# A change to a kernel

A Trainium2 kernel in raw Bass. Each change is traced through the code before it is run; then its result is given, and at the end why.

## The inputs

From the reference program:

~~~python
D_MODEL = 2048
BATCH = 1
SEQ = 256
DEPTH = 2
D_MIX = D_MODEL
HEAD_DIM = 128
N_HEADS_A = 8
N_HEADS_B = 8
D_A = N_HEADS_A * HEAD_DIM
D_B = N_HEADS_B * HEAD_DIM
IDX_HEADS = 16
IDX_DIM = 64
TOPK_MAX = 256
Q_BLOCK = 128
RET_CHUNK = 128
N_BUCKETS = 32
MAX_EXACT = 16
MAX_DISTANCE = 128
ROPE_BASE = 10000.0
EPS = 1e-6
IN_SIZES = (D_A, HEAD_DIM, HEAD_DIM, D_A, IDX_HEADS * IDX_DIM, IDX_DIM, IDX_HEADS, D_B, D_B, D_B, D_B)
N_IN = 2 * D_A + 2 * HEAD_DIM + IDX_HEADS * IDX_DIM + IDX_DIM + IDX_HEADS + 4 * D_B
DEPTH_2 = 1
PLE_DIM = 256
D_CONV = D_MODEL // 2
CONV_K = 3
D_REC = D_MODEL // 2
HG_HEAD_DIM = 128
HG_HEADS = D_REC // HG_HEAD_DIM
HG_VDIM = D_REC // HG_HEADS
CHUNK = 64
LB_FLOOR = 1e-30
IN_SPLITS = [D_CONV, D_CONV, D_CONV, D_CONV,
             D_REC, D_REC, D_REC, D_REC,
             D_MODEL, D_MODEL]
IN_COLS = sum(IN_SPLITS)
_drawn_inputs = setup_inputs
def setup_inputs(seed=0):
    out = dict(first_inputs(seed))
    for name, value in second_inputs(seed + 1).items():
        if name != "x":
            out[name + "_2"] = value
    return out
def setup_inputs(seed=0):
    import zlib
    import numpy as np
    out = dict(_drawn_inputs(seed))
    spreads = {}
    factors = {'q_norm_gain': 8.0,
     'k_norm_gain': 8.0,
     'ret_norm_gain': 4.968,
     'norm_mix_g_2': 4.236,
     'hg_norm_g_2': 64.0,
     'ple_norm_g_2': 64.0,
     'final_norm_g_2': 7.743,
     'p_2': 8.0,
     'w_ple_gate_2': 8.0,
     'w_ple_proj_2': 8.0}
    for name, (base, spread) in spreads.items():
        noise = np.random.default_rng([zlib.crc32(name.encode()), seed]).standard_normal(out[name].shape)
        drawn = base * np.exp(spread * noise) if base else spread * noise
        out[name] = __import__('jax').numpy.asarray(drawn.astype(out[name].dtype))
    for name, factor in factors.items():
        out[name] = (out[name] * factor).astype(out[name].dtype)
    return out
~~~

## The kernel

This version passes the check below. Parts that the changes do not touch are left out, as marked.

~~~python
from contextlib import ExitStack, contextmanager
import math
import numpy as np
import concourse.bass as bass
from concourse import mybir
F32 = mybir.dt.float32
F32R = mybir.dt.float32r
BF16 = mybir.dt.bfloat16
I32 = mybir.dt.int32
U8 = mybir.dt.uint8
ALU = mybir.AluOpType
ACT = mybir.ActivationFunctionType
AX = mybir.AxisListType.X
ds = bass.ds
P = 128
D = 2048
S = 256
M = S // P
KT = D // P
DEPTH = 2
HD = 128
# ... lines 22 to 29 left out
CH = 512
# ... lines 31 to 39 left out
VB = KB + DA
# ... lines 41 to 45 left out
C_ID = 0
# ... lines 47 to 67 left out
SPL = 4
# ... lines 69 to 94 left out
        self.eng, self.sem, self.n, self.i, self.per, self.base = eng, sem, start, None, 0, 0
    def next(self, more=1):
        self.n += more
        return self.n + self.base if self.i is None else self.i * self.per + (self.base + self.n)
    def skip(self, n):
        self.n += n
    def ahead(self, n):
        v = self.next(n)
        self.n -= n
        return v
# ... lines 105 to 115 left out
def build(nc, x, c, positions, rel_bias, norm_gain, w_mod, b_mod, w_in, q_norm_gain, k_norm_gain, ret_norm_gain,
# ... lines 117 to 119 left out
    with ctx:
        def sb(name, shape, dt=F32):
            return ctx.enter_context(nc.sbuf_tensor(name, shape, dt))
        def sem(name):
            return ctx.enter_context(nc.semaphore(name))
        xres = sb("xres", [P, M, D])
        ht_hi = sb("ht_hi", [P, KT, S], F32R)
        ht_lo = sb("ht_lo", [P, KT, S], F32R)
        proj = sb("proj", [P, M, 8192])
# ... lines 129 to 139 left out
        xn = sb("xn", [P, 2, M, P])
        ktile = proj[:, 0, N_IN:N_IN + S]
        mb = proj[:, 1, N_IN:N_IN + 384]
        st = sb("st", [P, 64])
# ... lines 144 to 146 left out
        ident = kst[:, C_ID:C_ID + P]
# ... lines 148 to 173 left out
        def v2(n, i=0, k=1):
            return vcol[:, P + V2[n][0] + i:P + V2[n][0] + i + k]
# ... lines 176 to 202 left out
        def level_views(dst, src, levels_of=range(LEVELS)):
# ... lines 204 to 210 left out
        def of_outputs(l):
            return lambda k: (None if k < NH else v2("ret_norm_gain", l * NH + k - NH), None)
        acc = ctx.enter_context(nc.psum_tensor("acc", [P, 2, M, CH], F32))
        tps = ctx.enter_context(nc.psum_tensor("tps", [P, 2, CH], F32))
        sps = ctx.enter_context(nc.psum_tensor("sps", [P, 2, CH], F32))
# ... lines 216 to 229 left out
        split_used = sem("split_used")
        acc_taken = sem("acc_taken")
# ... lines 232 to 260 left out
        rstd_ready = sem("rstd_ready")
        turn_in = sem("turn_in")
        turned = sem("turned")
        turn_hi = sem("turn_hi")
        turn_lo = sem("turn_lo")
        proj_ready = sem("proj_ready")
        x_ready = sem("x_ready")
# ... lines 268 to 331 left out
        p_landed = sem("p_landed")
# ... lines 333 to 349 left out
        REC, GATES = 4096, 8192
        W2_PARTS = [(REC, 2), (REC + 1024, 4), (REC + 3072, 2), (GATES, 8)]
        CG, BG, XA, ZA = 0, 1024, 2048, 3072
        CONV_PAIRS = [(CG, BG), (XA, ZA), (CG + CH, XA + CH), (BG + CH, ZA + CH)]
        def pair_mods(l, k):
            return tuple(tuple(c for c in (0, 1) if k + 2 * t + c in MODS[l]) for t in range(2))
# ... lines 356 to 413 left out
        def _(pe):
# ... lines 415 to 423 left out
            def gemm(turns, halves, group, width=CH, side=None, side_per=None, mods=((), ()), late=None, drain=True,
# ... lines 425 to 486 left out
                mod_n[0] += len(mods[0]) + (turns - 1) * len(mods[1])
                if late is not None and mods[0]:
                    pe.wait_ge(raw_read, lo.ahead(0))
                    mod_sums(late, (mod_n[0] - 1) % 2)
# ... lines 491 to 496 stand in the diff
                        pe.wait_ge(turn_in, t_in.next())
                        pe.wait_ge(turn_lo, t_lo.next())
                        for m in range(M):
                            tr = pe.transpose(tps[:, b, m * P:(m + 1) * P], xn[:, b, m, :], ident)
                        tr.then_inc(turned, 1)
# ... lines 502 to 504 left out
            pe.transpose(tps[:, 0, P:P + NV2], xn[0:NV2, 0, 0, :], ident[0:NV2, 0:NV2]).then_inc(vec_turned, 1)
# ... lines 506 to 513 left out
            def spread_keys(n):
# ... lines 515 to 518 left out
                for e in range(CH // w):
                    at = P * (g0 + e)
# ... lines 521 to 606 left out
            def heads(t, x, first):
# ... lines 608 to 612 left out
                for b in range(2):
# ... lines 614 to 624 left out
                    if x % 8 == 5:
                        pe.wait_ge(probs_ready, prb.next())
                        for n in range(3):
                            tr = pe.transpose(tps[:, b, n * P:(n + 1) * P], lg[:, b, n * P:(n + 1) * P], ident)
# ... lines 629 to 636 left out
            def retention(l, u):
# ... lines 638 to 640 left out
                for b in range(2):
                    h = 2 * p + b
                    if n == 0:
                        pe.wait_ge(rot_done, rd.next())
                        for w, col in enumerate((QB, KB)):
                            for m in range(M):
                                tr = pe.transpose(tps[:, b, w * S + m * P:w * S + (m + 1) * P],
# ... lines 648 to 665 left out
            for l in range(DEPTH):
                pe.wait_ge(mod_taken, m_taken.ahead(1))
                gemm(1, chunk_halves(2), 8, mods=pair_mods(l, 0), **({"turned_x": True} if l == 0 else {"turning": 0}))
                gemm(1, chunk_halves(2), 8, mods=pair_mods(l, 2), side=index_start, drain=False)
                gemm(1, chunk_halves(2), 8, mods=pair_mods(l, 4), side=index, drain=False)
                gemm(1, chunk_halves(2), 8, mods=pair_mods(l, 6), side=lambda t, x, first: gate_and_keys(l, x), drain=False)
                gemm(2, chunk_halves(2), 8, mods=pair_mods(l, 8), late=macc_h, side=heads,
# ... lines 673 to 679 stand in the diff
                wk, hk, hq = wks[w], hks[w], hqs[w]
                pe.wait_ge(hg_x1, hx1.next())
                pe.wait_ge(hg_x2, hx2.next())
# ... lines 683 to 705 left out
            def hgrn(t, x, first):
                g, n, c = 2 * t + x // 8, x % 8, x // 8
                begin = first and x < 8
                if n == 1:
                    pe.wait_ge(hg_in, hin.next())
                    for b in range(2):
                        for m in range(M):
                            tr = pe.transpose(tps[:, 0, b * S + m * P:b * S + (m + 1) * P], xn[:, b, m, :], ident)
# ... lines 714 to 725 left out
            def conv_turn(b, u=True, gate=True):
                pe.wait_ge(cv_in, cin.next())
                pe.wait_ge(cv_y, cy.next())
                for m in range(M):
                    if u:
                        tr = pe.transpose(tps[:, b, m * P:(m + 1) * P], xn[:, b, m, :], ident)
                    if gate:
                        tr = pe.transpose(tps[:, b, S + m * P:S + (m + 1) * P], lgc[:, b, m, :], ident)
# ... lines 734 to 737 left out
            def conv_second(t, x, first):
                if x in (2, 3, 5, 6):
                    conv_turn((2, 3, 5, 6).index(x) % 2, gate=False)
                if 10 <= x < 14:
                    if x == 10:
                        pe.wait_ge(hg_y, 1 + NH)
                    for b in range(2):
                        col = 3072 + (2 * (x - 10) + b) * P
                        pe.wait_ge(cv_y, cy.ahead(1 + b))
                        pe.wait_ge(turn_lo, t_lo.next())
                        for m in range(M):
                            tr = pe.transpose(tps[:, b, m * P:(m + 1) * P], proj[:, m, col:col + P], ident)
                        tr.then_inc(turned, 1)
            def outputs_ready(x):
                if x < 4:
                    pe.wait_ge(turn_lo, t_lo.ahead(2) - 6 + 2 * x)
                else:
                    pe.wait_ge(ya_lo, 2 * x - 6)
            def last_gates(t, x, first):
                if first and (x == 1 or x == 3):
                    pe.wait_ge(turn_lo, t_lo.ahead(2))
                    for b in range(2):
                        conv_turn(b, u=False)
            for col, n in W2_PARTS:
# ... lines 762 to 775 stand in the diff
        def _(act):
            act.sem_inc(acc_taken, 2)
            act.sem_inc(ret_taken, 2)
# ... lines 779 to 785 left out
            act.dma_start(xres[:, :, :], x_rows).then_inc(s_x, 16)
            landed = [Seen(act, s, 16 * 8) for s in raw_landed]
            slot_free = Seen(act, split_used)
            results = Seen(act, split_used, SPL)
            t_out = Seen(act, turned, 2)
# ... lines 791 to 794 left out
            def split(turns, nh, group, width=CH, halves=2, evac=None, side=None, side_per=None, mods=((), ()),
                      prior=None, flush=True, turning=None, scales=None):
                gb = nh // group
                def take(g, b):
                    act.wait_ge(split_used, results.next(group))
                    evac(g, b)
                def body(t, first):
                    own_mods = mods[0] if first else mods[1]
                    for x in range(nh):
                        j = x // halves % RAW
                        if x // 8 in own_mods:
                            j = 2 * j % RAW
                            if x % halves == 0:
                                landed[j + 1].skip(16)
                        if x % halves == 0:
                            act.wait_ge(raw_landed[j], landed[j].next(16))
                        act.wait_ge(split_used, slot_free.next())
                        act.activation(w_hi[:, x % SPL, :, 0:width],
                                       raw[:, j, 2 * (x % halves):2 * (x % halves) + 2, 0:width],
                                       ACT.Copy).then_inc(hi_ready, 1)
                        if turning is not None and first and turning <= 2 * x < 16:
                            for k in (2 * x, 2 * x + 1):
                                turn_tile(k, *(scales(k) if scales else (None, None)))
                        if x % group == min(3, group - 1):
# ... lines 819 to 828 stand in the diff
                if turns > 1:
                    per = {slot_free: nh, results: nh if evac else 0, **(side_per or {})}
                    per.update({s: 16 * nh // (RAW * halves) + 16 * len(mods[1]) for s in landed})
                    with loop(act, turns - 1, per) as i:
                        body(i + 1, False)
                if not evac:
                    results.skip(turns * nh)
                elif flush:
                    take(turns * gb - 1, (turns * gb - 1) % 2)
            def turn_tile(k, scale, bias, in_place=False):
                if in_place:
                    act.activation(ht_hi[:, k, :], xt(k), ACT.Identity, scale=scale, bias=bias).then_inc(turn_hi, 1)
                    return
                act.wait_ge(turned, t_out.next())
# ... lines 843 to 848 stand in the diff
                for m in range(M):
                    act.activation(proj[:, m, at + g * CH:at + (g + 1) * CH], xres[:, m, g * CH:(g + 1) * CH], ACT.Square,
                                   accum_out=st[:, 56 + 4 * m + g:57 + 4 * m + g]).then_inc(squares_ready, 1)
            def row_root():
                act.wait_ge(row_summed, rsum.next())
                act.activation(st[:, 2:4], st[:, 0:2], ACT.Sqrt, bias=eps, scale=1.0 / D).then_inc(root_ready, 1)
            act.wait_ge(vec_turned, 1)
            link(act.activation(vcol[:, :], tps[:, 0, 0:P + NV2], ACT.Copy))
            act.activation(v2("c", 0, KT), v2("c", 0, KT), ACT.Silu).then_inc(vec_ready, 1)
# ... lines 858 to 866 left out
            def scaled_rows():
                act.wait_ge(rstd_ready, 1)
                for m in range(M):
                    for e in range(2):
                        act.activation(xs[:, m, e * 1024:(e + 1) * 1024], xres[:, m, e * 1024:(e + 1) * 1024], ACT.Copy,
                                       scale=st[:, 22 + m:23 + m]).then_inc(xs_ready, 1)
            for n in range(24):
# ... lines 874 to 886 left out
                act.activation(o, o, ACT.Relu, bias=ones, scale=-1.0).then_inc(onehot_ready, 1)
                if n == 16 or n == 17:
                    act.wait_ge(onehot_used, 16)
                    act.activation(bias[:, :, (n - 16) * P:(n - 15) * P],
                                   bias_cols[n - 16].rearrange("p (k h) -> p h k", h=NH), ACT.Copy).then_inc(bias_ready, 1)
            act.wait_ge(onehot_used, 24)
            act.activation(bias[:, :, 2 * P:3 * P], bias_cols[0].rearrange("p (k h) -> p h k", h=NH),
                           ACT.Copy).then_inc(bias_ready, 1)
            act.wait_ge(xt_ready, KT // 2)
            rr, ktn, qtn, dr = (Seen(act, s) for s in (sums_ready, k_turned, qi_turned, dots_ready))
# ... lines 897 to 904 stand in the diff
            for l in range(DEPTH):
                if l:
                    for g in range(4):
                        act.wait_ge(x_ready, xr.next())
                        row_squares(g, D)
# ... lines 910 to 971 left out
                def retention(u):
# ... lines 973 to 977 left out
                    if u % 6 == 2 and u >= 8:
                        for b in range(2):
                            act.wait_ge(ret_out, rout.next())
                            for m in range(M):
                                q = C_QG + m * NH + 2 * (u // 6 - 1) + b
                                r = act.activation(ro[:, b, m, :], sps[:, b, m * P:(m + 1) * P], ACT.Copy,
                                                   scale=kst[:, q:q + 1])
# ... lines 985 to 999 left out
                split(1, 8, 8, width=TAIL, evac=to_proj(TAIL, base=NCH * CH), side=lambda t, x, first: retention(16 + x),
                      prior=(up12, 1))
                def last_pair_and_gates(t, x, first):
                    if first and x == 0:
                        retention(26)
                        act.wait_ge(acc_taken, first_acc + NCH + 1)
                        act.activation(proj[:, :, GB:GB + DA], proj[:, :, GB:GB + DA], ACT.Silu).then_inc(ga_ready, 1)
                    if first and x == 1:
                        retention(27)
                    if first and x == 4:
# ... lines 1010 to 1020 stand in the diff
                act.wait_ge(hg_a, hga.next())
                act.activation(hax, tps[:, 0, 0:P], ACT.Copy).then_inc(hg_axr, 1)
            def hgrn_squares():
                act.wait_ge(hg_o, hgo.next())
                for m in range(M):
                    act.activation(hy[:, m, :], tps[:, 1, S + m * P:S + (m + 1) * P], ACT.Square,
                                   scale=HD ** -0.5, accum_out=st[:, m:m + 1]).then_inc(hg_ss, 1)
# ... lines 1028 to 1031 left out
            def hgrn(t, x, first):
                n, c = x % 8, x // 8
                begin = first and x < 8
# ... lines 1035 to 1040 left out
                if n == 5:
# ... lines 1042 to 1044 left out
                    act.activation(hqs[c], tps[:, 0, 0:S], ACT.Copy).then_inc(hg_sig, 1)
# ... lines 1046 to 1048 left out
            def hgrn_end(t, x, first):
                if x == 0 or x == 8:
                    hgrn_cross()
                if x == 0:
                    hgrn_exp(1)
                if x == 3 or x == 11:
# ... lines 1055 to 1071 stand in the diff
            def conv_in(b):
                act.wait_ge(cv_turned, cvt.next())
                act.activation(ut[:, b, 2:258], tps[:, b, 0:S], ACT.Copy).then_inc(cv_u, 1)
            def conv_first(t, x, first):
# ... lines 1076 to 1085 left out
            def outputs(t, x, first):
# ... lines 1087 to 1089 left out
                if first and x in (2, 3, 6, 7):
                    for k in range(2) if x == 2 else range(2, 4) if x == 3 else range(2 * x - 8, 2 * x - 6):
                        act.wait_ge(cv_y, 2 + (NH if k < 4 else NH - 4 + k + 1))
                        act.activation(ht_hi[:, NH + k, :], yp[:, k, :], ACT.Copy).then_inc(ya_hi, 1)
            def conv_evac(pair):
# ... lines 1095 to 1122 stand in the diff
            row_root()
        @block.vector
        def _(dve):
            dve.sem_inc(raw_read, 8)
            dve.sem_inc(mod_taken, 1)
            dve.sem_inc(turn_lo, 2)
# ... lines 1129 to 1136 left out
                ins.then_inc(dve_link, 1)
                dve.wait_ge(dve_link, linked.next())
            hi = Seen(dve, hi_ready)
# ... lines 1140 to 1146 stand in the diff
                    evac(g, b)
                assert turns <= 2 or not mods[1]
                m_base, take_at = mod_at[0], 3 if late is None else 4
                left = mod_left[0]
                def body(t, first):
                    own_mods, m0 = (mods[0], m_base) if first else (mods[1], m_base + len(mods[0]))
                    for x in range(nh):
# ... lines 1154 to 1158 left out
                        dve.tensor_tensor(w_lo[:, x % SPL, :, 0:width],
                                          raw[:, j, 2 * (x % halves):2 * (x % halves) + 2, 0:width],
                                          w_hi[:, x % SPL, :, 0:width].bitcast(F32), ALU.subtract).then_inc(raw_read, 1)
# ... lines 1162 to 1165 left out
                        if x % halves == 0:
                            m_land[j].skip(16)
                        if x % 8 == take_at and (x // 8 - 1 in own_mods or (x < 8 and (left if first else 1 in mods[0]))):
                            mod_take(n_mod - 1)
                        if x // 8 in own_mods and x % 2:
                            mod_piece(macc if late is None else late, n_mod % 2, x % 8 // 2, j + 1)
# ... lines 1172 to 1177 stand in the diff
                if turns > 1:
                    per = {hi: nh, results: nh if evac else 0, **(side_per or {})}
                    if evac in owners:
                        per.update(owners[evac])
                    per.update({s: 16 * nh // (RAW * halves) + 16 * len(mods[1]) for s in m_land})
                    per[own] = nh + 8 * len(mods[1])
                    if mods[1]:
# ... lines 1185 to 1194 stand in the diff
            def turn_tile(k, scale, bias, in_place=False):
                dve.wait_ge(turn_hi, t_hi.next())
                b, h, o = k % 2, ht_hi[:, k, :].bitcast(F32), ht_lo[:, k, :]
                if bias is not None:
                    dve.wait_ge(turn_lo, t_lo.next())
                    src = xt(k) if in_place else tps[:, b, 0:S]
                    link(dve.tensor_scalar(ttmp2[:, b, :], src, scale, bias, ALU.mult, ALU.add))
                    r = dve.tensor_tensor(o, ttmp2[:, b, :], h, ALU.subtract)
                elif scale is not None:
                    r = dve.scalar_tensor_tensor(o, tps[:, b, 0:S], scale, h, ALU.mult, ALU.subtract)
                else:
                    r = dve.tensor_tensor(o, tps[:, b, 0:S], h, ALU.subtract)
# ... lines 1207 to 1212 stand in the diff
            link(dve.tensor_copy(pcol, pcol_i))
            for m in range(M):
                o, q = (slice(0, S), slice(0, S)) if m == 0 else (slice(S, 384), slice(P, S))
                r = dve.tensor_scalar(rel[:, o], prow[:, q], pcol[:, m:m + 1], None, ALU.subtract)
# ... lines 1217 to 1249 left out
            def mod_take(cm):
                dve.wait_ge(mod_summed, m_sum.next())
                dve.tensor_tensor(modc[:, ds(cm * 4, 4)], tps[:, 1, 0:4], vcol[:, ds(V1["b_mod"][0] + cm * 4, 4)],
                                  ALU.add).then_inc(mod_taken, 1)
            root, accs = Seen(dve, root_ready), Seen(dve, acc_taken, 2)
            sqr = Seen(dve, squares_ready)
            def row_sum():
                dve.wait_ge(squares_ready, sqr.next(8))
                dve.tensor_reduce(st[:, 0:2], st[:, 56:64].rearrange("p (m g) -> p m g", m=M), AX, ALU.add)\
                   .then_inc(row_summed, 1)
            def row_inverse():
                dve.wait_ge(root_ready, root.next())
                dve.reciprocal(st[:, 22:24], st[:, 2:4]).then_inc(rstd_ready, 1)
# ... lines 1263 to 1268 stand in the diff
                link(r)
                big = 1.5 * 2 ** 23
                link(dve.tensor_scalar(ang_n, ang, 1.0 / (2 * math.pi), big, ALU.mult, ALU.add))
                link(dve.tensor_scalar(ang_n, ang_n, -big, None, ALU.add))
# ... lines 1273 to 1304 left out
            gar, xfree, mbr = Seen(dve, ga_ready), Seen(dve, x_ready), Seen(dve, idx_causal)
            mbd = Seen(dve, mb_ready)
            mtk = Seen(dve, mod_taken, 1)
            for l in range(DEPTH):
# ... lines 1309 to 1393 left out
                def retention(u):
# ... lines 1395 to 1412 left out
                    if u % 6 == 4 and u >= 10:
                        dve.wait_ge(ret_root, rrt.next())
                        link(dve.reciprocal(st[:, 4:8], st[:, 0:4]))
                        for n in range(4):
                            col = VB + (2 * (u // 6 - 1) + n // 2) * HD
# ... lines 1418 to 1432 left out
                def last_outputs(t, x, first):
# ... lines 1434 to 1445 left out
                def gated(g, b):
                    dve.wait_ge(gate_bc, 16 * (l + 1))
                    dve.wait_ge(x_ready, xfree.next())
                    dve.tensor_tensor(proj[:, 1, b * 1024:(b + 1) * 1024].rearrange("p (m n) -> p m n", m=M),
                                      acc[:, b, :, :],
                                      proj[:, 0, ds(g * CH, CH)].unsqueeze(1).broadcast_to([P, M, CH]),
                                      ALU.mult).then_inc(acc_taken, 1)
                owners[gated] = {xfree: 2}
                def last_pair(t, x, first):
                    if first and x == 0:
# ... lines 1456 to 1467 stand in the diff
            def hgrn_merge():
                dve.wait_ge(hg_a, har.next())
                for r in range(5):
                    dve.sem_inc(dve_passed, 1)
                    src = (sps[:, r // 2, r % 2 * S:(r % 2 + 1) * S] if r < 4 else tps[:, 1, 0:S])\
# ... lines 1473 to 1492 left out
            def hgrn(t, x, first):
                g, n, c = 2 * t + x // 8, x % 8, x // 8
                begin = first and x < 8
# ... lines 1496 to 1530 left out
            for col, n in W2_PARTS:
                accs.skip(n)
                if col == GATES:
                    link(dve.memset(hat, 0.0))
# ... lines 1535 to 1542 stand in the diff
                b = k % 2
                dve.wait_ge(cv_u, cuu.next())
                link(dve.tensor_scalar(ct[:, b, :], ut[:, b, 2:258], one(cw, 16 + k), None, ALU.mult))
                link(dve.scalar_tensor_tensor(ct[:, b, :], ut[:, b, 1:257], one(cw, 8 + k), ct[:, b, :], ALU.mult, ALU.add))
# ... lines 1547 to 1569 left out
            def last_outputs(t, x, first):
# ... lines 1571 to 1587 left out
            for n, side in enumerate((hgrn_end, None, conv_first, conv_second)):
                accs.skip(2)
                split(1, 16, 8, side=side)
                if n == 0:
                    dve.memset(ut, 0.0).then_inc(cv_pad, 1)
# ... lines 1593 to 1608 stand in the diff
                ins = dve.tensor_tensor(e, acc[:, b, :, :], e, ALU.mult)
                ins.then_inc(acc_taken, 1)
                dve.wait_ge(acc_taken, accs.next())
                xs = xres[:, :, g * CH:(g + 1) * CH]
                dve.tensor_tensor(xs, xs, e, ALU.add).then_inc(x_ready, 1)
            split(1, 4, 1, halves=1, evac=embedding)
            row_scale()
            dve.wait_ge(rstd_ready, 3 * DEPTH + 3)
# ... lines 1617 to 1621 left out
        def _(pool):
# ... lines 1623 to 1629 left out
            xfree = Seen(pool, turned)
            rstd, accs = Seen(pool, rstd_ready), Seen(pool, acc_taken, 2)
# ... lines 1632 to 1636 left out
            def turn(n, make):
                with loop(pool, n, {xfree: 2}) as i:
                    for b in range(2):
                        pool.wait_ge(turned, xfree.next())
                        make(xn[:, b, :, :], 2 * i + b).then_inc(turn_in, 1)
            def x_tile(o, k):
                return pool.tensor_tensor(o, xres[:, :, ds(k * P, P)], bc(st[:, 22:24], P), ALU.mult)
            def proj_tile(col):
                return lambda o, k: pool.tensor_copy(o, proj[:, :, ds(col + k * P, P)])
# ... lines 1646 to 1651 left out
            for l in range(DEPTH):
# ... lines 1653 to 1707 left out
                pool.wait_ge(acc_taken, accs.next(4))
                turn(NH // 2, lambda o, k: pool.tensor_tensor(o, proj[:, :, ds(VB + k * P, P)], proj[:, :, ds(GB + k * P, P)],
                                                              ALU.mult))
                for g in range(4):
                    pool.wait_ge(acc_taken, accs.next())
                    b = g % 2
# ... lines 1714 to 1721 stand in the diff
            def hgrn_scale():
                pool.wait_ge(hg_ss, hss.next(2))
                link(pool.tensor_tensor(st[:, 2:4], st[:, 0:2], eps.broadcast_to([P, M]), ALU.add))
                pool.tensor_tensor(st[:, 4:6], st[:, 2:4], kst[:, C_PW:C_PW + 2], ALU.pow).then_inc(hg_rstd, 1)
            def hgrn_inputs(g):
                pool.wait_ge(hg_turned, hin.next())
                pool.tensor_copy(xn[:, 0, :, :], proj[:, :, g * HD:(g + 1) * HD])
                pool.tensor_copy(xn[:, 1, :, :], proj[:, :, 1024 + g * HD:1024 + (g + 1) * HD]).then_inc(hg_in, 1)
# ... lines 1730 to 1747 left out
            def conv_inputs(k, u=True, gate=True):
                b, at = k % 2, slice(k * P, (k + 1) * P)
# ... lines 1750 to 1756 left out
            pool.wait_ge(acc_taken, accs.next(4))
            for k in range(4):
                conv_inputs(k)
            pool.wait_ge(acc_taken, accs.next(2))
            for k in range(4, 8):
                conv_inputs(k, gate=False)
            pool.wait_ge(acc_taken, accs.next(2))
# ... lines 1764 to 1776 stand in the diff
def kernel(**inputs):
    import concourse.bacc as bacc
    from concourse.bass_utils import run_bass_kernel_spmd
# ... lines 1780 to 1789 left out
~~~

## The check

Each version is built for the chip and then run in the instruction-level simulator with its race detector on. The run must end, and the outputs must be finite and agree with the reference within bounds. A version can fail by a data race, a semaphore race, a deadlock, NaN or inf, wrong values, a read of memory that it has not written, or a refusal by the build. The simulator fills memory that was never written with NaN and refuses most reads of bytes that still belong to an earlier tile.

## Change 1, to the kernel above

~~~diff
--- before.py
+++ after.py
@@ -491,6 +491,33 @@
             mod_n = [8]
             def chunk_halves(n):
                 return [(h % SPL, (2 * h, 2 * h + 1)) for h in range(8)] * n
+            early = [0]
+            def early_pair(p, source, wait):
+                if p == 0:
+                    early[0] = t_lo.n
+                wait(p)
+                for e in range(2):
+                    pe.wait_ge(turn_lo, t_lo.ahead(0))
+                    for m in range(M):
+                        o = e * S + m * P
+                        tr = pe.transpose(tps[:, p % 2, o:o + P], source(2 * p + e, m), ident)
+                tr.then_inc(turned, 2)
+                t_lo.skip(2)
+            def early_side(at, source, wait):
+                def side(t, x, first):
+                    if at < x <= at + 6:
+                        early_pair(x - at - 1, source, wait)
+                return side
+            def late_side(source, wait):
+                def side(t, x, first):
+                    if x == 3 or x == 4:
+                        early_pair(x + 3, source, wait)
+                return side
+            def early_ready(x):
+                if x < 8:
+                    pe.wait_ge(turn_lo, early[0] + 2 * x + 4)
+            def x_columns(k, m):
+                return xres[:, m, k * P:(k + 1) * P]
             def turn(n):
                 with loop(pe, n, {t_in: 2, t_lo: 2}):
                     for b in range(2):
@@ -673,7 +700,13 @@
                      side_per={a: 4 for a in (qn, qtr, prb, ptr, yr)}, drain=False)
                 gemm(1, chunk_halves(2), 8, side=lambda t, x, first: retention(l, x), drain=False)
                 gemm(1, chunk_halves(1), 8, width=TAIL, side=lambda t, x, first: retention(l, 16 + x), drain=False)
-                gemm(2, chunk_halves(2), 8, mods=pair_mods(l, 15), turning=0)
+                if l == 0:
+                    gemm(2, chunk_halves(2), 8, mods=pair_mods(l, 15), turning=0)
+            def x_added(p):
+                if p in (0, 4, 6):
+                    pe.wait_ge(x_ready, 2 + 4 * (DEPTH - 1) + (2 if p == 0 else p // 2 + 1))
+            gemm(1, chunk_halves(2), 8, turning=0, drain=False)
+            gemm(1, chunk_halves(2), 8, side=early_side(8, x_columns, x_added), drain=False)
             hin, hx1, hx2, hat_r, haxr, hyr = (Seen(pe, s) for s in (hg_in, hg_x1, hg_x2, hg_at, hg_axr, hg_y))
             hsig = Seen(pe, hg_sig, 1)
             def hgrn_scores(w):
@@ -762,14 +795,33 @@
                 if col == GATES:
                     gemm(n // 2, chunk_halves(2), 8, side=hgrn, drain=False,
                          side_per={s: 2 for s in (hin, hsig, hx1, hx2, hat_r, haxr, hyr)})
+                elif col == REC:
+                    gemm(n // 2, chunk_halves(2), 8, drain=False, ready=early_ready, side=late_side(x_columns, x_added))
                 else:
-                    gemm(n // 2, chunk_halves(2), 8, drain=False, turning=0 if col == REC else None)
+                    gemm(n // 2, chunk_halves(2), 8, drain=False)
             for side in (hgrn_end, None, conv_first, conv_second):
                 gemm(1, chunk_halves(2), 8, side=side, drain=False)
-            gemm(4, chunk_halves(1), 4, ready=outputs_ready, side=last_gates)
-            gemm(2, chunk_halves(2), 8, turning=0)
-            gemm(2, chunk_halves(2), 8, turning=0)
-            turn(1)
+            def mixed(p):
+                pe.wait_ge(turn_in, t_in.next(2))
+            def mixed_columns(k, m):
+                return xn[:, k % 2, m, :]
+            def x_mixed(p):
+                if p in (0, 4, 6):
+                    pe.wait_ge(acc_taken, mixed_from + (2 if p == 0 else p // 2 + 1))
+            gemm(3, chunk_halves(1), 4, ready=outputs_ready, side=last_gates, drain=False)
+            gemm(1, chunk_halves(1), 4, side=early_side(0, mixed_columns, mixed), drain=False)
+            mixed_from = taken.n + 2
+            gemm(1, chunk_halves(2), 8, ready=early_ready, side=late_side(mixed_columns, mixed), drain=False)
+            gemm(1, chunk_halves(2), 8, side=early_side(8, x_columns, x_mixed), drain=False)
+            gemm(1, chunk_halves(2), 8, ready=early_ready, side=late_side(x_columns, x_mixed), drain=False)
+            def embedded(p):
+                pe.wait_ge(p_landed, 16)
+            def embedding_columns(k, m):
+                return proj[:, m, 6144 + k * P:6144 + (k + 1) * P]
+            def last_side(t, x, first):
+                if x == 10:
+                    early_pair(0, embedding_columns, embedded)
+            gemm(1, chunk_halves(2), 8, side=last_side, drain=False)
             pe.wait_ge(turn_lo, t_lo.ahead(2))
             gemm(1, [(j, (0, 1)) for j in range(4)], 1)
         @block.scalar
@@ -819,10 +871,10 @@
                             g = x // group - 1
                             if evac and not (first and x < group):
                                 take(t * gb + g, g % 2)
-                            if first and x < group and prior:
-                                at, n = prior
-                                act.wait_ge(split_used, results.next(8))
-                                at(n, n % 2)
+                        if first and prior and x == 3:
+                            at, n = prior
+                            act.wait_ge(split_used, results.next(8))
+                            at(n, n % 2)
                         if side:
                             side(t, x, first)
                 body(0, True)
@@ -843,6 +895,19 @@
                 kw = {n: v for n, v in (("scale", scale), ("bias", bias)) if v is not None}
                 act.activation(ht_hi[:, k, :], tps[:, k % 2, 0:S], ACT.Copy if bias is None else ACT.Identity,
                                **kw).then_inc(turn_hi, 1)
+            def early_pair(p, gain=None):
+                act.wait_ge(turned, t_out.next(2))
+                for e in range(2):
+                    k = 2 * p + e
+                    act.activation(ht_hi[:, k, :], tps[:, p % 2, e * S:(e + 1) * S], ACT.Copy,
+                                   **({"scale": v2(gain, k)} if gain else {})).then_inc(turn_hi, 1)
+            def early_tiles(x, begin, end, gain=None):
+                if begin is not None and 5 <= x - begin < 8:
+                    early_pair(x - begin - 5, gain)
+                if end and x < 3:
+                    early_pair(x + 3, gain)
+                if end and (x == 7 or x == 8):
+                    early_pair(x - 1, gain)
             xr = Seen(act, x_ready, 2)
             rsum = Seen(act, row_summed)
             def row_squares(g, at):
@@ -897,8 +962,22 @@
             qnt, mx, pbt = Seen(act, qn_turned, 2), Seen(act, max_ready), Seen(act, probs_turned)
             rqt_t, rout, rvar = Seen(act, rqk_turned), Seen(act, ret_out), Seen(act, ret_var)
             gtu, grd, gout = Seen(act, gate_turned), Seen(act, gate_rows), Seen(act, gate_out)
-            def to_proj(width=CH, func=ACT.Copy, base=0, step=CH):
+            def scaled_by_row(o, b, func):
+                for m in range(M):
+                    r = act.activation(o[:, m, :], acc[:, b, m, :], func, scale=st[:, 22 + m:23 + m])
+                r.then_inc(acc_taken, 1)
+            def row_steps(x, wait, count):
+                if x in (5, 6, 9):
+                    for g in (0, 1) if x == 5 else (2,) if x == 6 else (3,):
+                        wait(g)
+                        row_squares(g, D)
+                if x == 10:
+                    row_root()
+                    act.wait_ge(rstd_ready, count)
+            def to_proj(width=CH, func=ACT.Copy, base=0, step=CH, rows=False):
                 def evac(g, b):
+                    if rows:
+                        return scaled_by_row(proj[:, :, ds(base + g * step, width)], b, func)
                     act.activation(proj[:, :, ds(base + g * step, width)], acc[:, b, :, 0:width], func)\
                        .then_inc(acc_taken, 1)
                 return evac
@@ -1010,11 +1089,11 @@
                         act.wait_ge(gate_out, gout.next(16))
                         act.dma_start(proj[:, 0, 0:D], gates[l * KT:(l + 1) * KT, :].rearrange("k p -> (k p)")
                                       .partition_broadcast(P)).then_inc(gate_bc, 16)
-                split(2, 16, 8, mods=pair_mods(l, 15), side=last_pair_and_gates, turning=0, scales=of_outputs(l))
-            for g in range(4):
-                act.wait_ge(x_ready, xr.next())
-                row_squares(g, D)
-            row_root()
+                if l == 0:
+                    split(2, 16, 8, mods=pair_mods(l, 15), side=last_pair_and_gates, turning=0, scales=of_outputs(l))
+                else:
+                    split(1, 16, 8, side=last_pair_and_gates, turning=0, scales=of_outputs(l))
+            split(1, 16, 8, side=lambda t, x, first: early_tiles(x, 8, False, "norm_mix_g_2"))
             hgt, hgf, hgd1, hgd2, hga, hgo = (Seen(act, s) for s in (hg_turned, hg_f, hg_d1, hg_d2, hg_a, hg_o))
             hgt.skip(1)
             def hgrn_cross():
@@ -1055,17 +1134,19 @@
                     hgrn_squares()
             ngroups = 2 + DEPTH * (NCH + 1 + 4)
             prior = None
+            def first_columns(t, x, first):
+                early_tiles(x, None, True, "norm_mix_g_2")
+                row_steps(x, lambda g: act.wait_ge(x_ready, xr.next()), 3 * DEPTH + 1)
             for col, n in W2_PARTS:
                 if col >= GATES:
-                    evac = to_proj(func=ACT.Sigmoid, base=4096)
+                    evac = to_proj(func=ACT.Sigmoid, base=4096, rows=True)
                 else:
-                    evac = to_proj(func=ACT.Copy if col == REC + 1024 else ACT.Silu, base=col - REC)
+                    evac = to_proj(func=ACT.Copy if col == REC + 1024 else ACT.Silu, base=col - REC, rows=True)
                 if col == GATES:
                     split(n // 2, 16, 8, evac=evac, side=hgrn, side_per={s: 2 for s in (hgt, hgf, hgd1, hgd2, hga, hgo)},
                           prior=prior, flush=False)
                 else:
-                    split(n // 2, 16, 8, evac=evac, prior=prior, flush=False, turning=0 if col == REC else None,
-                          scales=lambda k: (v2("norm_mix_g_2", k), None))
+                    split(n // 2, 16, 8, evac=evac, side=first_columns if col == REC else None, prior=prior, flush=False)
                 prior = evac, n - 1
                 ngroups += n
             cvt = Seen(act, cv_turned, 2)
@@ -1095,28 +1176,33 @@
                 def evac(g, b):
                     col = pair[g]
                     o = cg2[:, :, col:col + CH] if col < BG else proj[:, :, col - BG:col - BG + CH]
-                    act.activation(o, acc[:, b, :, :], ACT.Silu if col >= ZA else ACT.Copy).then_inc(acc_taken, 1)
+                    scaled_by_row(o, b, ACT.Silu if col >= ZA else ACT.Copy)
                 return evac
             for pair, side in zip(CONV_PAIRS, (hgrn_end, None, conv_first, conv_second)):
                 evac = conv_evac(pair)
                 split(1, 16, 8, evac=evac, side=side, prior=prior, flush=False)
                 prior = evac, 1
                 ngroups += 2
-            split(4, 8, 4, side=outputs, prior=prior)
+            split(3, 8, 4, side=outputs, prior=prior)
+            split(1, 8, 4, side=lambda t, x, first: early_tiles(x, 0, False))
             def last_inputs(t, x, first):
-                if first and x == 8:
+                early_tiles(x, None, True)
+                if x == 10:
                     act.dma_start(proj[:, :, 6144:6400], p_2[0, 0].rearrange("(m p) d -> p m d", p=P))\
                        .then_inc(p_landed, 16)
                     act.dma_start(proj[:, 0, 4096:6144], final_norm_g_2.partition_broadcast(P)).then_inc(fin_g, 16)
-            split(2, 16, 8, side=last_inputs, turning=0)
-            for g in range(4):
-                act.wait_ge(acc_taken, ngroups + 8 + g + 1)
-                row_squares(g, D)
-            row_root()
-            split(2, 16, 8, evac=to_proj(func=ACT.Sigmoid), turning=0, scales=lambda k: (v2("ple_norm_g_2", k), None))
-            for k in range(2):
-                turn_tile(k, None, None)
-            split(1, 4, 1, halves=1)
+            split(1, 16, 8, side=last_inputs)
+            split(1, 16, 8, side=lambda t, x, first: early_tiles(x, 8, False, "ple_norm_g_2"))
+            def gate_columns(t, x, first):
+                early_tiles(x, None, True, "ple_norm_g_2")
+                row_steps(x, lambda g: act.wait_ge(acc_taken, ngroups + 8 + g + 1), 3 * DEPTH + 2)
+            def embedding_tiles(t, x, first):
+                if x == 14:
+                    early_pair(0)
+            gate_first, gate_last = (to_proj(func=ACT.Sigmoid, base=a, rows=True) for a in (0, 2 * CH))
+            split(1, 16, 8, evac=gate_first, side=gate_columns, flush=False)
+            split(1, 16, 8, evac=gate_last, side=embedding_tiles, prior=(gate_first, 1), flush=False)
+            split(1, 4, 1, halves=1, prior=(gate_last, 1))
             for g in range(4):
                 act.wait_ge(x_ready, 2 + 8 + g + 1)
                 row_squares(g, D)
@@ -1140,7 +1226,7 @@
             results = Seen(dve, split_used, SPL)
             t_hi, t_lo = Seen(dve, turn_hi), Seen(dve, turn_lo)
             def split(turns, nh, group, width=CH, halves=2, evac=None, side=None, side_per=None, mods=((), ()),
-                      late=None, turning=None, scales=None):
+                      late=None, turning=None, scales=None, prior=None, flush=True):
                 gb = nh // group
                 def take(g, b):
                     dve.wait_ge(split_used, results.next(group))
@@ -1172,6 +1258,10 @@
                         if evac and x % group == min(3, group - 1) and not (first and x < group):
                             g = x // group - 1
                             take(t * gb + g, g % 2)
+                        if first and prior and x == 3:
+                            at, n, size = prior
+                            dve.wait_ge(split_used, results.next(size))
+                            at(n, n % 2)
                         if side:
                             side(t, x, first)
                 body(0, True)
@@ -1185,10 +1275,10 @@
                         per.update({m_free: len(mods[1]), m_sum: len(mods[1])})
                     with loop(dve, turns - 1, per) as i:
                         body(i + 1, False)
-                if evac:
+                if not evac:
+                    results.skip(turns * nh)
+                elif flush:
                     take(turns * gb - 1, (turns * gb - 1) % 2)
-                else:
-                    results.skip(turns * nh)
                 mod_at[0] += len(mods[0]) + (turns - 1) * len(mods[1])
                 mod_left[0] = nh // 8 - 1 in (mods[0] if turns == 1 else mods[1])
             owners = {}
@@ -1207,6 +1297,24 @@
                 if bias is None:
                     t_lo.skip(1)
                 r.then_inc(turn_lo, 1)
+            def early_pair(p, gain=None):
+                dve.wait_ge(turn_hi, t_hi.next(2))
+                for e in range(2):
+                    k = 2 * p + e
+                    src, h, o = tps[:, p % 2, e * S:(e + 1) * S], ht_hi[:, k, :].bitcast(F32), ht_lo[:, k, :]
+                    if gain:
+                        r = dve.scalar_tensor_tensor(o, src, v2(gain, k), h, ALU.mult, ALU.subtract)
+                    else:
+                        r = dve.tensor_tensor(o, src, h, ALU.subtract)
+                    t_lo.skip(1)
+                    r.then_inc(turn_lo, 1)
+            def early_tiles(x, begin, end, gain=None):
+                if begin is not None and 5 <= x - begin < 8:
+                    early_pair(x - begin - 5, gain)
+                if end and x < 3:
+                    early_pair(x + 3, gain)
+                if end and (x == 7 or x == 8):
+                    early_pair(x - 1, gain)
             dve.memset(rb_diag, 0.0).then_inc(rb_zeroed, 1)
             dve.wait_ge(s_pos, 48)
             dve.tensor_copy(prow, prow_i)
@@ -1263,6 +1371,11 @@
             def row_scale():
                 row_sum()
                 row_inverse()
+            def row_steps(x):
+                if x == 9:
+                    row_sum()
+                if x == 10:
+                    row_inverse()
             def angles():
                 for m in range(M):
                     r = dve.tensor_scalar(ang[:, m, :], kst[:, C_INV:C_INV + HD // 2], pcol[:, m:m + 1], None, ALU.mult)
@@ -1456,12 +1569,20 @@
                         retention(26)
                     if first and x == 1:
                         retention(28)
-                split(2, 16, 8, evac=gated, mods=pair_mods(l, 15), side=last_pair, turning=0, scales=of_outputs(l))
+                if l == 0:
+                    split(2, 16, 8, evac=gated, mods=pair_mods(l, 15), side=last_pair, turning=0, scales=of_outputs(l))
+                else:
+                    split(1, 16, 8, evac=gated, side=last_pair, turning=0, scales=of_outputs(l), flush=False)
+                    split(1, 16, 8, evac=lambda g, b: gated(g + 2, b), prior=(gated, 1, 8), flush=False,
+                          side=lambda t, x, first: early_tiles(x, 8, False, "norm_mix_g_2"))
                 if mod_left[0]:
                     mod_take(mod_at[0] - 1)
                     mod_left[0] = False
                 accs.skip(4)
-            row_scale()
+            prior = (gated, 3, 8)
+            def first_columns(t, x, first):
+                early_tiles(x, None, True, "norm_mix_g_2")
+                row_steps(x)
             hsg, hln, hwr, har, hrt = (Seen(dve, s) for s in (hg_sig, hg_ln, hg_w, hg_a, hg_rstd))
             bsc = hb.rearrange("p (m t) -> p m t", m=M)
             lfs = hs[:, 0:S].rearrange("p (m t) -> p m t", m=M)
@@ -1535,8 +1656,8 @@
                     split(n // 2, 16, 8, side=hgrn,
                           side_per={hsg: 2, hln: 2, hwr: 2, har: 2, hrt: 2, hbd: 2, linked: 12})
                 else:
-                    split(n // 2, 16, 8, turning=0 if col == REC else None,
-                          scales=lambda k: (v2("norm_mix_g_2", k), None))
+                    split(n // 2, 16, 8, side=first_columns if col == REC else None, prior=prior)
+                    prior = None
             cuu = Seen(dve, cv_u)
             cw = v2("conv_w_2", 0, 24)
             def conv_taps(k, gate):
@@ -1593,16 +1714,25 @@
             def merge(g, b):
                 gt = proj[:, :, ds(6144 - b * 2048 + (g - b) * (CH // 2), CH)]
                 dve.tensor_tensor(gt, acc[:, b, :, :], gt, ALU.mult).then_inc(acc_taken, 1)
-            split(4, 8, 4, evac=merge, side=last_outputs)
+            split(3, 8, 4, evac=merge, side=last_outputs, flush=False)
+            split(1, 8, 4, evac=lambda g, b: merge(g + 6, b), prior=(merge, 5, 4), flush=False,
+                  side=lambda t, x, first: early_tiles(x, 0, False))
             def add_x(g, b):
                 xs = xres[:, :, ds(g * CH, CH)]
                 dve.tensor_tensor(xs, acc[:, b, :, :], xs, ALU.add).then_inc(acc_taken, 1)
-            split(2, 16, 8, evac=add_x, turning=0)
-            row_scale()
+            split(1, 16, 8, evac=add_x, prior=(merge, 7, 4), flush=False,
+                  side=lambda t, x, first: early_tiles(x, None, True))
+            split(1, 16, 8, evac=lambda g, b: add_x(g + 2, b), prior=(add_x, 1, 8), flush=False,
+                  side=lambda t, x, first: early_tiles(x, 8, False, "ple_norm_g_2"))
             accs.skip(8 + 4)
-            split(2, 16, 8, turning=0, scales=lambda k: (v2("ple_norm_g_2", k), None))
-            for k in range(2):
-                turn_tile(k, None, None)
+            def gate_columns(t, x, first):
+                early_tiles(x, None, True, "ple_norm_g_2")
+                row_steps(x)
+            def embedding_tiles(t, x, first):
+                if x == 14:
+                    early_pair(0)
+            split(1, 16, 8, prior=(add_x, 3, 8), side=gate_columns)
+            split(1, 16, 8, side=embedding_tiles)
             dve.wait_ge(acc_taken, accs.next(4))
             def embedding(g, b):
                 e = proj[:, :, g * CH:(g + 1) * CH]
@@ -1714,8 +1844,7 @@
                     t = xres[:, :, g * CH:(g + 1) * CH]
                     pool.tensor_tensor(t, t, proj[:, 1, b * 1024:(b + 1) * 1024].rearrange("p (m n) -> p m n", m=M),
                                        ALU.add).then_inc(x_ready, 1)
-            pool.wait_ge(rstd_ready, rstd.next())
-            turn(KT // 2, x_tile)
+            xfree.skip(KT)
             hin, hbr, hwr, hss = (Seen(pool, s) for s in (hg_turned, hg_b, hg_w, hg_ss))
             pool.wait_ge(acc_taken, accs.next(4))
             accs.skip(12)
@@ -1764,13 +1893,15 @@
             for k in range(4, 8):
                 conv_inputs(k, u=False)
             xfree.skip(NH)
-            pool.wait_ge(acc_taken, accs.next(8))
-            turn(KT // 2, lambda o, k: pool.tensor_tensor(o, proj[:, :, ds(4096 + k * P, P)], proj[:, :, ds(6144 + k * P, P)],
-                                                          ALU.add))
-            pool.wait_ge(rstd_ready, rstd.next())
-            turn(KT // 2, x_tile)
-            pool.wait_ge(p_landed, 16)
-            turn(1, proj_tile(6144))
+            def mix(col):
+                return lambda o, k: pool.tensor_tensor(o, proj[:, :, ds(4096 + col + k * P, P)],
+                                                       proj[:, :, ds(6144 + col + k * P, P)], ALU.add)
+            pool.wait_ge(acc_taken, accs.next(4))
+            turn(KT // 4, mix(0))
+            pool.wait_ge(acc_taken, accs.next(2))
+            turn(KT // 8, mix(8 * P))
+            pool.wait_ge(acc_taken, accs.next(2))
+            turn(KT // 8, mix(12 * P))
 _INS = ["x", "c", "positions", "rel_bias", "norm_gain", "w_mod", "b_mod", "w_in", "q_norm_gain", "k_norm_gain",
         "ret_norm_gain", "w_out", "p_2", "norm_mix_g_2", "w_in_2", "conv_w_2", "lb_param_2", "hg_norm_g_2",
         "w_a_out_2", "w_b_out_2", "w_o_2", "ple_norm_g_2", "w_ple_gate_2", "w_ple_proj_2", "final_norm_g_2"]
~~~

### Trace

1. Hunks in order.
- PE helpers `early_pair`, `early_side`, `late_side`, `early_ready`: a pair of tiles in one `tps` bank, `turn_lo`, `turned` +2.
- PE layer 1: last `gemm(2…)` becomes two `gemm(1…)`; transposes read `xres` directly.
- PE W2 and tail: early pairs replace `turning=0` and `turn(1)`; new waits on `acc_taken`, `p_landed`.
- ACT `split`: `prior` moves to `x == 3`; ACT `early_pair`/`early_tiles`; `scaled_by_row`, `row_steps`, `rows=True`.
- ACT schedule: squares and root go inside W2's first split and the gate split; the p load moves to x 10.
- DVE `split` gains `prior`, `flush`; early pairs; `gated`, `merge`, `add_x` are deferred.
- Pool: `x_tile` turns go, `xfree.skip(KT)`, mix in three parts.

2. Is a `tps` bank free when `early_pair` writes it? `turn_lo` starts at 2. With n0 = `t_lo.n` at pair 0, pair p waits n0+2p, so 2p-2 tiles of this set are done, pairs 0..p-2. Pair 2 (bank 0) waits n0+4, so pair 0 is done; pair 7 waits n0+14, so pairs 0..5 are done. For p = 0 the wait alone leaves the two preceding tiles open. Those tiles were operands of the gemm already issued, whose halves wait for them (`turning=0`, `early_ready` or `outputs_ready`), so they are done. The DVE waits `t_hi.next(2)`, both ACT reads, before reading that bank: no ACT/DVE collision.

3. Is `ht` overwritten while still read? Pair 0 is transposed at x = 9 and replaces tiles 0 and 1, which half 8 reads; pair 5 at x = 14 replaces those of half 13. Pairs 6 and 7 come at x = 3, 4 of the next gemm, after halves 14 and 15. The Trainium skill's TensorE page says matmuls start and complete in program order, so `turned` implies those reads ended. ACT waits `t_out.next(2)`; the DVE follows through `turn_hi`. `early_ready(x)` wants n0+2x+4 = 2 + n0 + (2x+2), exactly the tiles through 2x+1. The body of `gemm` that places `side` is left out; a lag of one half is allowed by `at < x`.

4. Deadlock in the four-slot ring? PE pair 4 at x = 13 needs pair 2, done by ACT at x = 15; that needs half 11 released, which is past. Pair 5 at x = 14 needs pair 3, done at x = 0 of the next split, needing half 12. In the next gemm, half 6 needs pair 6 from ACT x = 7, which needs half 3; half 7 needs ACT x = 8, which needs half 4. In the short 8-half split pair 4 (x = 5) needs pair 2 from ACT x = 7, needing half 3; pair 5 (x = 6) needs the following x = 0, needing half 4. All those halves precede the waiting point.

5. Does x arrive? `x_added`: p = 0 waits 2+4+2 = 8 (columns g 0, 1, pairs 0..3), p = 4 waits 9, p = 6 waits 10. `gated(1)` runs as prior at DVE x = 3, `gated(2)` at x = 11, needing half 7 while PE stands no earlier than x = 9. `gated(3)` runs at x = 3 of W2's first split, whose slot needs old half 15; PE waits for it at its x = 3. DVE pairs 3..5 before it were already transposed. No cycle.

6. Can ACT and DVE increments of `acc_taken` swap? ACT's first W2 evacuation is at x = 11; at x = 9 it waited for x_ready of g = 3, made after `gated(3)`. So DVE increments come first. That wait also closes the overwrite of `proj[:, :, 0:512]`, still holding the gate row and the pool's operand.

7. Is rstd there for `scaled_by_row`? Squares come at x = 5 (g 0, 1), 6, 9: eight increments. DVE x = 9 sums, ACT x = 10 roots after `row_summed`, DVE x = 10 inverts, ACT then waits 3*DEPTH+1; the final wait 3*DEPTH+3 fits that count. The first scaled evacuation is at x = 11. Each PSUM partition is a token, m its row block, so `st[:, 22 + m]` as ACT scale equals the removed scaling of x; the gains stay on the columns in `early_pair`. Square scratch 2048..4095 lies off evacuation columns 0..1023. Only the second m increments `acc_taken`; ACT is strict FIFO per the Trainium skill's PSUM page.

8. Does the mix read merged columns? Even g writes 6144+256g, odd g 4096+256(g-1). Groups 0..3 complete offsets 0..1023, tiles 0..7: `KT // 4` = 4 trips of 2. Groups 4, 5 give tiles 8..11, groups 6, 7 tiles 12..15. Merge 5 is prior at x = 3 with size 4, merge 6 at x = 7, merge 7 prior at x = 3 of the add split. `xn`: tile 2 waits three beyond the base, met only when pair 0 adds its 2, both slots read. PE's `t_in.next(2)` waits for both makes.

9. `mixed_from = taken.n + 2`: with 2 initial credits and N groups issued, all merges done is N+2; p = 0 waits two additions, 4 three, 6 four. This agrees with ACT's `ngroups + 8 + g + 1`, provided `taken.n` holds the total after a loop; `loop` is left out.

10. The p and `final_norm_g_2` loads at ACT x = 10 overwrite 6144..6399 and 4096..6143. ACT x = 8 waited for pair 7's transposes, hence every mix read. PE waits `p_landed` at x = 10 of the last gate gemm, and tiles 0 and 1 were read by half 8.

11. Tail: the DVE waits `accs.next(4)` before its last split, while gate group 3 is taken by ACT at x = 3 of that split. Could that lock? ACT x = 0..3 need old halves 12..15 released; the DVE finished their low parts, and PE group 1 had its bank from `gate_first` at x = 3. The raw slots were read too. ACT reaches x = 3 without the DVE. Closed.

12. `pair_mods(1, 15)` is dropped on PE, ACT and DVE alike; `MODS` is left out, and nothing printed shows an entry there. Pool's `xfree.skip(KT)` matches eight pairs of +2.

13. No fault follows from the printed lines. The riskiest access is pair p's transpose over a `tps` bank and then `ht`, closed by `pe.wait_ge(turn_lo, t_lo.ahead(0))` and `turned`. The forecast is a pass, with the unseen `gemm` body and `loop` as the remaining doubt.

Verdict before the run: it passes the check (chance of passing: 77 in 100).

### Result

The version passed the check. It also gave the right result on a Trainium2 chip.

## Why change 1 passed

A near version failed with a data race:

~~~text
RaceCondition: Single-core race (core 0)
READ(xres) without proper synchronization with prior op WRITE(xres) which is DVE instruction #1853, but this READ is only synchronized with DVE instructions through #1852.
Prior Instruction I-15846 : DVE TensorTensor wait:S[split_used]>=564 out=[dt.float32@xres_set+1536:[[4096, 128], [2048, 2], [1, 512]]] in=[dt.float32@acc_set+1024:[[2048, 128], [1, 1024]], dt.float32@xres_set+1536:[[4096, 128], [2048, 2], [1, 512]]] op=AluOpType.add  update:S[acc_taken]++1
[cut]
~~~

From that version to this one:

~~~diff
--- before.py
+++ after.py
@@ -811,5 +811,5 @@
             gemm(3, chunk_halves(1), 4, ready=outputs_ready, side=last_gates, drain=False)
             gemm(1, chunk_halves(1), 4, side=early_side(0, mixed_columns, mixed), drain=False)
-            mixed_from = taken.n
+            mixed_from = taken.n + 2
             gemm(1, chunk_halves(2), 8, ready=early_ready, side=late_side(mixed_columns, mixed), drain=False)
             gemm(1, chunk_halves(2), 8, side=early_side(8, x_columns, x_mixed), drain=False)
~~~

The easiest place to break is the PE reading `xres` directly while the DVE's `add_x` still adds into it. `mixed_from = taken.n + 2` keeps it right. If N groups have been issued, `acc_taken` with its 2 initial credits reads N+2 once all merges are done, so pairs 0, 4 and 6 wait for N+4, N+5 and N+6: two, three and four additions.

The near version's `mixed_from = taken.n` makes pair 6 wait only for N+4. The bank wait of the gate gemm's first group likely raises that to N+5, the third addition. The `turn_lo` wait of pair 6 adds nothing more: it needs pair 4, which the DVE finishes at x = 1, while `prior=(add_x, 3, 8)` runs at x = 3.

So columns from 1536 are read with the last addition unordered. This fits the message: the write is at `xres_set+1536`, and the read is ordered only through #1852. The reader is cut from the message; the transposes of pair 6 are the likely one. Earlier pairs escaped: pair 4 waits for pair 2, which the DVE handles at x = 15, after the third addition at x = 11. The rule, that every DVE write must be ordered before the read, comes from the message; the counts come from the code.

The trace in hindsight. The forecast was right. Step 9 decided it: "all merges done is N+2" and two, three and four additions for pairs 0, 4 and 6 recount correctly. Step 13 named the `tps` and `ht` overwrite as riskiest; the near failure lay in step 9's count instead.

Step 11 also holds. Its "PE group 1" is group 1 of the last gate gemm, which contains the old halves 12..15; that group reuses the bank that `prior=(gate_first, 1)` empties at x = 3 of that gemm's split.

Steps 3, 9 and 12 rested on left-out lines: the `gemm` body, `loop` and `MODS`. The pass settles these doubts for this build.

To carry over. When an engine starts reading a buffer directly and waits on a credit-started counter, count the initial credits into the base, and check the last chunk separately, because bank and buffer waits can hide a base that is too low for the earlier chunks.
